# A change to a kernel

A Trainium2 kernel in raw Bass. Each change is traced through the code before it is run; then its result is given, and at the end why.

## The inputs

From the reference program:

~~~python
D_MODEL = 1024
BATCH = 1
SEQ = 1024
DEPTH = 2
DEC_BATCH = 8
DEC_SEQ = 4
PAST_LEN = 4096
PAGE_SIZE = 128
N_MIXERS = 2
N_ATTN_LAYERS = (DEPTH + 1) // 2
N_MLSTM_LAYERS = DEPTH // 2
N_META = 16
EPS = 1e-6
ATT_HEADS = 16
ATT_KV_HEADS = 4
ATT_GROUP = ATT_HEADS // ATT_KV_HEADS
ATT_HEAD_DIM = D_MODEL // ATT_HEADS
WINDOW = 128
ATT_BLOCK = 128
NUM_BUCKETS = 32
MAX_DISTANCE = 128
ML_HEADS = 4
ML_DK = (D_MODEL // 2) // ML_HEADS
ML_DV = D_MODEL // ML_HEADS
ML_CHUNK = 64
GATE_SOFTCAP = 15.0
D_FF = 4 * D_MODEL
kernel_name = "hybrid_swa_sink_mlstm_decoder_step"
~~~

The reference program's inputs, by name, type and shape:

~~~text
x_prompt: float32 [1, 1024, 1024]
x_sample: float32 [8, 4, 1024]
cache_k: float32 [1, 8, 128, 4, 64]
cache_v: float32 [1, 8, 128, 4, 64]
state_C: float32 [1, 8, 4, 128, 256]
state_n: float32 [1, 8, 4, 128]
state_m: float32 [1, 8, 4]
meta_tokens: float32 [16, 1024]
rel_table: float32 [32, 16]
norm_mix: float32 [2, 1024]
norm_mlp: float32 [2, 1024]
attn_w_qkv: float32 [1, 1024, 1536]
attn_q_norm: float32 [1, 64]
attn_k_norm: float32 [1, 64]
attn_sinks: float32 [1, 16]
attn_w_o: float32 [1, 1024, 1024]
mlstm_w_in: float32 [1, 1024, 3072]
mlstm_w_gate: float32 [1, 1024, 8]
mlstm_b_gate: float32 [1, 8]
mlstm_out_norm: float32 [1, 1024]
mlstm_w_out: float32 [1, 1024, 1024]
mlp_w_up: float32 [2, 1024, 4096]
mlp_w_down: float32 [2, 4096, 1024]
~~~

## The kernel

This version passes the check below. Parts that the changes do not touch are left out, as marked.

~~~python
from contextlib import ExitStack
import numpy as np
import concourse.bass as bass
from concourse import mybir
F32 = mybir.dt.float32
F32R = mybir.dt.float32r
ACT = mybir.ActivationFunctionType
ALU = mybir.AluOpType
AX = mybir.AxisListType.X
P = 128
D = 1024
KC = D // P
SEQ, META, NB, NS = 1024, 16, 8, 4
SAMPLE = NB * NS
BLK = 128
NBLK = SEQ // BLK
# ... lines 17 to 22 left out
TILES = NBLK + 1
LAST = SAMPLE + META
EPS = 1e-6
QH, KH, HD, WIN = 16, 4, 64, 128
# ... lines 27 to 122 left out
def build(nc, a, out, scratch):
    with ExitStack() as ctx:
        R0 = 16512
        R1 = R0 + 37024
# ... lines 127 to 129 left out
        WHI = RAW + 16384
        WLO = WHI + 16384
        R4 = WLO + 16384
        BUF = 4320
        R5 = R4 + 2 * BUF + 1088
# ... lines 135 to 139 left out
        def at(name, offset, shape, dt=F32):
            return nc.alloc_sbuf_tensor_at(name, shape, dt, offset=offset)
# ... lines 142 to 173 left out
        bias = at("bias", R0 + 8608 + 9216, [P, QH, 2 * BLK])
# ... lines 175 to 182 left out
        sinks = at("sinks", at_c + 160, [P, QH])
        nsinks = at("nsinks", at_c + 224, [P, QH])
# ... lines 185 to 199 left out
        def sem(name):
            return ctx.enter_context(nc.semaphore(name))
# ... lines 202 to 208 left out
        out_ready = sem("out_ready")
        out_free = sem("out_free")
# ... lines 211 to 215 left out
        qk_sum, qk_ln, qk_rstd, qk_normed = sem("qk_sum"), sem("qk_ln"), sem("qk_rstd"), sem("qk_normed")
# ... lines 217 to 253 left out
        V_LAST = 11
# ... lines 255 to 307 left out
        def norm_hi_act(act, m, f, x, h_hi):
            t = norm_cols(m)
            nc.scalar.activation(h_hi[:, f, t], x[:, f, t], ACT.Copy,
                                 scale=gains[:, gain_of[m], f:f + 1]).then_inc(norm_hi, 1)
# ... lines 312 to 383 left out
        def norm_rstd_act(act, m):
            r, w = (rstd1(), TG1) if m == 3 else (rstd[:, :, :], TG)
            acc_hi_act(act, m)
            for g in range(3):
                act.wait_ge(norm_summed, 3 * m + g + 1)
                nc.scalar.activation(r[:, g, :], ps[:, norm_bank(m, g), 0:w], ACT.Ln, scale=1.0 / D,
                                     bias=eps[:, 0:1]).then_inc(norm_ln, 1)
            act.wait_ge(norm_ln, 3 * m + 3)
            nc.scalar.activation(r, r, ACT.Exp, scale=-0.5).then_inc(norm_rstd, 1)
        def times_rstd(dst, n, scale=1.0, rows=slice(0, P), w=TG):
# ... lines 394 to 591 left out
        def first_units_dve(dve):
# ... lines 593 to 619 left out
            dve.wait_ge(out_ready, 2)
# ... lines 621 to 661 left out
        def v_edge_pool(pool, half):
            if half:
                pool.wait_ge(vt_ready, 3)
                pool.wait_ge(out_free, V_LAST + 1)
            else:
                pool.wait_ge(out_free, 1)
# ... lines 668 to 676 left out
        def qkv_side_pe(pe, u, g):
# ... lines 678 to 683 left out
            if u >= V_UNITS:
# ... lines 685 to 687 left out
                nc.tensor.matmul(o, head_ones_r[:, :], hsq_lo[:, g * TG:g * TG + TG], start=False, stop=True
                                 ).then_inc(qk_sum, 1)
            else:
                pe.wait_ge(out_free, u + 1)
# ... lines 692 to 703 left out
        def qkv_side_act(act, u, groups=range(3)):
            for g in groups:
                s = 3 * (u - V_UNITS) + g
                act.wait_ge(qk_sum, s + 1)
# ... lines 708 to 711 left out
                nc.scalar.activation(head_rstd[:, g, :], ps[:, side_bank(3 * u + g), 0:TG], ACT.Ln,
                                     scale=1.0 / HD, bias=eps[:, 0:1]).then_inc(qk_ln, 1)
# ... lines 714 to 716 left out
        def qkv_act(act):
            for u in range(1, 12):
# ... lines 719 to 726 left out
                if V_UNITS <= u < V_LAST:
                    act.wait_ge(out_free, u + 1)
                    if u > V_UNITS:
                        act.wait_ge(qk_sum, 3 * (u - V_UNITS))
# ... lines 731 to 755 left out
        def qkv_dve(dve):
            for u in range(2, 12):
# ... lines 758 to 763 left out
                dve.wait_ge(out_ready, u + 1)
                if u == V_LAST:
                    dve.wait_ge(qk_normed, 3 * (V_LAST - V_UNITS))
# ... lines 767 to 802 left out
        def v_cross(sp, gp):
            if gp == 0:
                sp.wait_ge(v_taken, 3)
                sp.wait_ge(t_done, 2)
# ... lines 807 to 829 left out
        line = at("line", R0 + 35232, [QH, LINE])
        s_bias = at("s_bias", R1, [P, WIN + NS])
# ... lines 832 to 838 left out
        def head_of(step, k):
            return 8 * (step // 2) + 4 * (k % 2) + 2 * (step % 2) + k // 2
# ... lines 841 to 846 left out
        def bias_read(sp):
# ... lines 848 to 850 left out
            for p0 in range(0, P, COPIES):
                c0, e0, e_src = (0, 3 * HD, 0) if p0 < HD else (HD, 0, 3 * HD)
                for to, src, w in ((c0, c0, 3 * HD), (e0, e_src, HD)):
                    sp.dma_start(bias[p0:p0 + COPIES, :, to:to + w],
                                 line_src(BLK - 1 - p0 + src, [[LINE - 1, COPIES], [BLK * LINE, QH], [1, w]])
                                 ).then_inc(att_in, 16)
        NG = 4 * TILES
        P_BUFS = 4
# ... lines 859 to 878 stand in the diff
        def p_buf(n):
# ... lines 880 to 896 stand in the diff
            return 4 * step + 2 * (k % 2) + k // 2
        def main_at(k):
            return HD * (k % 2)
        def edge_at(k):
            return BLK * (1 - k % 2)
        def scores_of(n, k):
            return ps[:, 2 * (n % 2) + k % 2, 2 * BLK * (k // 2):2 * BLK * (k // 2) + SEEN]
        def bias_of(n, step, k):
            h = head_of(step, k)
            if n % TILES == 0:
                return bias[0:META, h, BLK:BLK + META]
            return bias[:, h, 0:SEEN] if k % 2 else bias[:, h, HD:HD + SEEN]
        def block_of(n):
            step, b = divmod(n, TILES)
            return (COL_M, META, step, b) if b == 0 else (BLK * (b - 1), BLK, step, b)
# ... lines 912 to 914 left out
        def att_block_scores_pe(n):
            qc, nq, step, b = block_of(n)
            gp, ip = divmod(step, 2)
            for i in range(2):
                for half, par, to, kc, w in ((0, 1, 0, -BLK, SEEN), (1, 0, 0, -HD, SEEN), (1, 1, HD, -HD, BLK),
                                             (0, 0, 0, -HD, BLK), (1, 1, 0, HD, HD), (0, 0, BLK, -BLK, HD)):
                    rows, qs = slice(HD * par, HD * par + HD), slice(HD * half, HD * half + HD)
                    last = nc.tensor.matmul(scores_of(n, 2 * i + par)[qs, to:to + w],
                                            q[rows, 4 * gp + 2 * ip + i, qc:qc + BLK][:, qs],
                                            kn[rows, gp, qc + kc:qc + kc + w], start=True, stop=True)
            return last
        def att_scores_pe(pe, n):
            qc, nq, step, b = block_of(n)
            gp, ip = divmod(step, 2)
            if n == 1:
                pe.wait_ge(pool_made, 4)
            if n >= 2:
                pe.wait_ge(s_taken, n - 1)
            if b >= 2:
                att_block_scores_pe(n).then_inc(s_done, 1)
                return
            for k in range(4):
                rows = slice(HD * (k % 2), HD * (k % 2) + HD)
                lhsT = q[rows, 4 * gp + 2 * ip + k // 2, qc:qc + nq]
                if b == 0:
                    last = nc.tensor.matmul(scores_of(n, k)[0:nq, 0:nq], lhsT, kn[rows, gp, qc:qc + nq],
# ... lines 941 to 943 left out
                if b == 1:
                    nc.tensor.matmul(o[:, 0:HD - META], ones[rows, :], unseen[rows, 0:HD - META], start=True, stop=True)
                    nc.tensor.matmul(o[:, HD - META:HD], lhsT, kn[rows, gp, COL_M:COL_M + META], start=True, stop=True)
                    nc.tensor.matmul(o[:, HD:BLK], lhsT, kn[rows, gp, qc:qc + HD], start=True, stop=True)
            if b:
                for half, kc in enumerate((qc - BLK, qc + HD)):
                    for k in range(4):
# ... lines 951 to 955 left out
                        else:
                            last = nc.tensor.matmul(o, q[rows, 4 * gp + 2 * ip + k // 2, qc:qc + BLK][:, qs],
                                                    kn[rows, gp, kc:kc + HD], start=True, stop=True)
            last.then_inc(s_done, 1)
        def att_transpose_pe(pe, n):
            qc, nq, step, b = block_of(n)
            pe.wait_ge(prob_ready, n + 1)
            if n >= 1:
                pe.wait_ge(pT_ready, n)
            for k in range(4):
                pr = prob_of(n, k)
                if b:
                    pr = pr[:, main_at(k):main_at(k) + BLK]
                last = nc.tensor.transpose(ps[0:nq, 4, BLK * k:BLK * k + nq], pr, ident[0:nq, 0:nq])
            if n == 1:
# ... lines 971 to 977 stand in the diff
            qc, nq, step, b = block_of(n)
            gp, ip = divmod(step, 2)
            if n >= 2:
                pe.wait_ge(o_taken, n - 1)
            turns_pe(pe, n)
            if n == 0:
                pe.wait_ge(vmeta_done, 1)
            if n == 2 * TILES:
# ... lines 986 to 992 left out
        def att_own_values_pe(n):
            qc, nq, step, b = block_of(n)
            gp = step // 2
# ... lines 996 to 1002 left out
        def att_edge_values_pe(n):
            qc, nq, step, b = block_of(n)
            gp = step // 2
            o, edge = outs_of(n), probT_of(n)[:, 4 * BLK:6 * BLK].rearrange("p (i s) -> p i s", i=2)
            if b == 0:
                own = probT_of(n)[0:nq, 0:4 * BLK].rearrange("p (k s) -> p k s", k=4)
                for par in range(2):
                    cols = slice((2 * gp + par) * HD, (2 * gp + par) * HD + HD)
                    last = nc.tensor.matmul(o[HD * par:HD * par + HD, :, 0:nq], v_meta[:, cols], own[:, par:4:2, 0:nq],
# ... lines 1012 to 1030 left out
        def att_first_pe(pe, i):
            if i == 0:
                pe.wait_ge(out_free, V_LAST)
# ... lines 1034 to 1045 left out
        def att_pe(pe):
            for n in range(2, NG + 6, 2):
                if 6 <= n < NG + LAG:
                    att_transpose_pe(pe, n - 4)
                if n == NG:
                    turn_k_pe(pe, 0)
                    turn_k_pe(pe, 1)
                if n == NG + 2:
                    sample_scores_pe(pe)
                if n < NG:
# ... lines 1056 to 1062 left out
                if 6 <= n < NG + LAG:
                    att_transpose_pe(pe, n - 3)
                if n >= 4:
                    att_pair_values_pe(pe, [j for j in (n - 5, n - 4) if 0 <= j < NG])
                if n == NG:
                    turn_k_pe(pe, 2)
                    turn_k_pe(pe, 3)
        def att_softmax_dve(dve, n):
            qc, nq, step, b = block_of(n)
            b3 = p_buf(n)
            st = stat[0:nq, b3, :, :]
            dve.wait_ge(s_done, n + 1)
            if n >= P_BUFS:
                dve.wait_ge(t_done, n - P_BUFS + 1)
            if n == 2:
                dve.wait_ge(qk_sum, 30)
            if n == P_BUFS:
                dve.wait_ge(out_ready, V_LAST + 1)
            if n == P_BUFS + 1:
                dve.wait_ge(out_free, V_LAST + 1)
            w = SEEN if b else META
            for k in range(4):
                last = nc.vector.tensor_tensor_reduce(
                    out=prob_of(n, k), in0=scores_of(n, k)[0:nq, 0:w], in1=bias_of(n, step, k), scale=-1.0,
# ... lines 1087 to 1127 stand in the diff
            qc, nq, step, b = block_of(n)
            act.wait_ge(t_done, n + 1)
            if n >= 3:
                act.wait_ge(pv_done, n - 2)
            if b:
                src, dst = ps[:, 4:6, :].rearrange("p b s -> p (b s)")[:, 0:6 * BLK], probT_of(n)
            else:
                src = ps[0:nq, 4, :].rearrange("p (k s) -> p k s", k=4)[:, :, 0:nq]
                dst = probT_of(n)[0:nq, 0:4 * BLK].rearrange("p (k s) -> p k s", k=4)[:, :, 0:nq]
            nc.scalar.activation(dst, src, ACT.Copy).then_inc(pT_ready, 1)
        def o_views(n):
            qc, nq, step, b = block_of(n)
            gp, ip = divmod(step, 2)
            c = 4 * gp + 2 * ip
            src = ps[:, 6 + n % 2, 0:2 * BLK].rearrange("p (i s) -> p i s", i=2)[:, :, 0:nq]
            return src, o_hi[:, c:c + 2, qc:qc + nq], o_lo[:, c:c + 2, qc:qc + nq]
        def att_o_dve(dve, n):
# ... lines 1145 to 1149 left out
            nc.vector.tensor_tensor(lo, src, hi.bitcast(F32), ALU.subtract).then_inc(o_taken, 1)
        def att_first_act(act):
            qkv_side_act(act, V_LAST - 1, (0,))
            att_exp_act(act, 0)
            qkv_side_act(act, V_LAST - 1, (1,))
            att_exp_act(act, 1)
            qkv_side_act(act, V_LAST - 1, (2,))
        def att_act(act):
            for n in range(READY + 1, NG + LAG):
                if n == 3:
                    att_pT_act(act, 0)
                    att_exp_act(act, 2)
# ... lines 1162 to 1165 left out
                if 3 < n <= NG:
                    att_exp_act(act, n - 1)
                if n == NG + 1:
# ... lines 1169 to 1224 left out
        def sample_loads(sp):
            sp.wait_ge(out_ready, 12)
# ... lines 1227 to 1233 left out
        def clear_spread_pool(pool):
            pool.wait_ge(out_ready, 12)
            nc.gpsimd.memset(q_big[:, :, :, :], 0.0).then_inc(q_spread, 1)
        def spread_dve(dve, g):
            if g == 0:
                dve.wait_ge(out_ready, 12)
# ... lines 1240 to 1247 left out
        def turn_k_pe(pe, j):
            if j == 0:
                pe.wait_ge(kc_in, 64)
                pe.wait_ge(s_taken, NG - 1)
# ... lines 1252 to 1266 left out
        def sample_bias_pool(pool, part):
            if part == 0:
                pool.wait_ge(kc_in, 64)
                pool.wait_ge(s_taken, 2 * TILES)
# ... lines 1271 to 1282 left out
        def sample_scores_pe(pe):
            pe.wait_ge(s_taken, NG)
# ... lines 1285 to 1296 left out
        def sample_softmax_dve(dve):
# ... lines 1298 to 1300 left out
            for t in range(4):
                nc.vector.tensor_tensor_reduce(
                    out=s_prob[:, t, :], in0=sc[:, t, :], in1=sb_new[:, t, :], scale=-1.0, scalar=s_sink[:, 1:2],
                    op0=ALU.add, op1=ALU.min, accum_out=s_stat[:, 1, t:t + 1]).then_inc(ss_dve, 1)
# ... lines 1305 to 1307 left out
        def sample_exp_act(act):
            act.wait_ge(ss_dve, 5)
            for t in range(4):
                nc.scalar.activation(s_prob[:, t, :], s_prob[:, t, :], ACT.Exp, scale=-1.0, bias=s_stat[:, 1, t:t + 1],
                                     accum_out=s_stat[:, 3, t:t + 1])
            nc.scalar.activation(s_stat[:, 4, :], s_stat[:, 2, :], ACT.Exp).then_inc(ss_exp, 1)
        def sample_scale_dve(dve):
            dve.wait_ge(ss_exp, 1)
            nc.vector.tensor_tensor(s_stat[:, 3, :], s_stat[:, 3, :], s_stat[:, 4, :], ALU.add).then_inc(ss_dve, 1)
# ... lines 1317 to 1367 left out
        def add_x_dve(dve, n, f, x, m):
            dve.wait_ge(out_ready, n + 1)
            view, w = (grp1, TG1) if m == 3 else (grp, TG)
            nc.vector.tensor_tensor(view(x[:, f, :]), view(x[:, f, :]), ps[:, out_banks(n):out_banks(n) + 3, 0:w],
                                    ALU.add).then_inc(out_free, 1)
        x_back = x_in[0:KC]
        def reload_x(sp):
            sp.wait_ge(s_taken, NG)
# ... lines 1376 to 1392 left out
        def wo_pe(pe):
            pe.wait_ge(w_lo_ready, U_WO + 1)
            pe.wait_ge(o_taken, NG - TILES + 4)
            group_pe(pe, U_WO, N_WO, 0, o_hi, o_lo, TG)
            pe.wait_ge(o_taken, NG - TILES + 7)
            group_pe(pe, U_WO, N_WO, 1, o_hi, o_lo, TG)
            pe.wait_ge(o_taken, NG)
# ... lines 1400 to 1406 left out
            group_pe(pe, U_WO, N_WO, 2, o_hi, o_lo, TG).then_inc(out_ready, 1)
            group_pe(pe, U_WO + 1, N_WO + 1, 2, o_hi, o_lo, TG).then_inc(out_ready, 1)
            for c in range(2, KC):
                pe_unit(pe, U_WO + c, N_WO + c, o_hi, o_lo, taken=o_lo_read if c == KC - 1 else None)
        def project_act(act, u0, n0, m, x, h_hi):
            for c in range(KC):
                split_hi_static(act, u0 + c + AHEAD)
                act.wait_ge(out_free, n0 + c + 1)
                norm_act(act, m, c, x, h_hi)
        def project_dve(dve, u0, n0, m, x, h_hi, h_lo):
            for c in range(KC):
                split_lo_static(dve, u0 + c + AHEAD)
                if c >= 2:
                    norm_acc_dve(dve, m, c - 1)
                if c == KC - 1:
                    first_norm_lo_dve(dve, m, x, h_hi, h_lo, o_lo_read, 1)
                dve.wait_ge(x_back[c], 32)
# ... lines 1424 to 1430 stand in the diff
        def since(name, layer, count):
            return count + (SHARED.get(name, NG) + layer * PER_LAYER[name])
        def mlp_cols(layer):
            return (slice(0, T), TG, grp) if layer == 0 else (slice(0, COL_M), TG1, grp1)
        def half_cols(layer):
            return (T if layer == 0 else COL_M) // 2
        def mlp_rstd(layer):
            return rstd[:, :, :] if layer == 0 else rstd1()
# ... lines 1439 to 1475 left out
        def mlp_slice_sp(sp, layer, i, entry):
# ... lines 1477 to 1485 left out
            else:
                sp.wait_ge(ring_lo_ready, since("ring_lo_ready", layer, i * EVENTS + (E_M0 + NPROD - EVENTS)))
            load_unit(2, 2 * P)
            if not entry:
                sp.wait_ge(ring_lo_ready, since("ring_lo_ready", layer, i * EVENTS))
            load_unit(3, 3 * P)
            sp.wait_ge(ring_lo_ready, since("ring_lo_ready", layer, i * EVENTS + (E_J2 + 1)))
            load_unit(0, 4 * P)
            sp.wait_ge(ring_lo_ready, since("ring_lo_ready", layer, i * EVENTS + (E_J3 + 1)))
            load_pair(0)
            sp.wait_ge(ring_lo_ready, since("ring_lo_ready", layer, i * EVENTS + (E_J0 + 1)))
            load_pair(1)
            sp.wait_ge(ring_lo_ready, since("ring_lo_ready", layer, i * EVENTS + (E_M0 + M_OF["P3", 0] + 1)))
            load_pair(2)
            sp.wait_ge(ring_lo_ready, since("ring_lo_ready", layer, i * EVENTS + (E_M0 + M_OF["P3", 1] + 1)))
            load_pair(3)
            sp.wait_ge(ring_lo_ready, since("ring_lo_ready", layer, i * EVENTS + (E_M0 + M_OF["P3", 2] + 1)))
            load_unit(1, 5 * P)
        def mlp_sp(sp, layer, u0):
# ... lines 1505 to 1513 left out
            sp.wait_ge(ring_lo_ready, since("ring_lo_ready", layer, i * EVENTS - 1))
            sp.dma_start(raw_unit8(2), up[:, :, 512 * i + 256:512 * i + 384]).then_inc(ring_in[0], 16)
            sp.wait_ge(ring_lo_ready, since("ring_lo_ready", layer, i * EVENTS))
            sp.dma_start(raw_unit8(3), up[:, :, 512 * i + 384:512 * i + 512]).then_inc(ring_in[1], 16)
            sp.wait_ge(prod, since("prod", layer, STRASSEN * NPROD))
# ... lines 1519 to 1537 left out
        def prod_hi(act, layer, i, m):
# ... lines 1539 to 1544 left out
            if m < 3:
                act.wait_ge(up_ready, since("up_ready", layer, i * 4 + 3))
            elif m < 7:
                act.wait_ge(up_ready, since("up_ready", layer, i * 4 + 4))
            elif m < RING:
                act.wait_ge(up_ready, since("up_ready", layer, i * 4 + 5))
            else:
                act.wait_ge(prod, since("prod", layer, i * NPROD + (m - RING + 1)))
            nc.scalar.activation(ring_prod(m)[0], raw_block(p, kh, fh), ACT.Copy).then_inc(ring_hi_ready, 1)
        def prod_lo(dve, layer, i, m):
# ... lines 1555 to 1558 left out
            nc.vector.tensor_tensor(lo, raw_block(p, kh, fh), hi.bitcast(F32), ALU.subtract
                                    ).then_inc(ring_lo_ready, 1)
        def weight_sum_pool(pool, layer, i, p, n):
# ... lines 1562 to 1567 left out
            elif n == 1:
                pool.wait_ge(ring_lo_ready, since("ring_lo_ready", layer, split_of("P7")))
                nc.gpsimd.tensor_tensor(a21, a22, a21, ALU.subtract).then_inc(w_sum, 1)
            elif n == 2:
                pool.wait_ge(ring_lo_ready, since("ring_lo_ready", layer, split_of("P1")))
                pool.wait_ge(w_sum, since("w_sum", layer, i * 16 + (4 * p + 2)))
                nc.gpsimd.tensor_tensor(a11, a11, a21, ALU.add).then_inc(w_sum, 1)
            else:
                pool.wait_ge(ring_lo_ready, since("ring_lo_ready", layer, split_of("P2")))
# ... lines 1577 to 1584 left out
        def factor_hi(act, layer, i, idx, f, entry):
            if f in T_OF:
                act.wait_ge(t_made, since("t_made", layer, i * 8 + (4 * idx + T_OF[f] + 1)))
            elif f == 0:
                act.wait_ge(act_sqd, since("act_sqd", layer, i * 4 + (2 * idx + 1)))
                if idx == 0 and not entry:
                    act.wait_ge(prod, since("prod", layer, i * NPROD))
# ... lines 1592 to 1595 left out
        def factor_lo(dve, layer, i, idx, f):
            h = half_cols(layer)
            dve.wait_ge(fac_hi, since("fac_hi", layer, i * NFAC + (FAC_OF[idx, f] + 1)))
            nc.vector.tensor_tensor(f_lo[:, f, idx, 0:h], factor_src(layer, f), f_hi[:, f, idx, 0:h].bitcast(F32),
                                    ALU.subtract).then_inc(fac_lo, 1)
        def t_pool(pool, layer, i, idx, n):
# ... lines 1602 to 1604 left out
            if n == 0:
                pool.wait_ge(fac_lo, since("fac_lo", layer, split_of(0)))
# ... lines 1607 to 1611 left out
            elif n == 2:
                pool.wait_ge(fac_lo, since("fac_lo", layer, split_of(1)))
                nc.gpsimd.tensor_tensor(a1, b2, a1, ALU.subtract).then_inc(t_made, 1)
            else:
                pool.wait_ge(fac_lo, since("fac_lo", layer, split_of(2)))
# ... lines 1617 to 1636 left out
        def square_act(act, layer, i, j):
            t = mlp_cols(layer)[0]
            act.wait_ge(up_taken, since("up_taken", layer, i * 4 + (j + 1)))
            nc.scalar.activation(act_sq[j % 2][:, t], act_sq[j % 2][:, t], ACT.Square).then_inc(act_sqd, 1)
        def relu_dve(dve, layer, i, j, split=None):
            _, w, view = mlp_cols(layer)
            b = up_banks(layer, j)
            dve.wait_ge(up_ready, since("up_ready", layer, i * 4 + (j + 1)))
            if split is not None:
                dve.wait_ge(fac_lo, since("fac_lo", layer, split))
            nc.vector.scalar_tensor_tensor(out=view(act_sq[j % 2][:, :]), in0=ps[:, b:b + 3, 0:w], scalar=0.0,
                                           in1=mlp_rstd(layer), op0=ALU.max, op1=ALU.mult
                                           ).then_inc(up_taken, 1)
        def add_dve(dve, layer, i, m, x):
# ... lines 1651 to 1655 left out
            dve.wait_ge(prod, since("prod", layer, i * NPROD + (m + 1)))
            if before:
                dve.wait_ge(added, since("added", layer, i * NPROD + (before[-1] + 1)))
            o = x[:, 2 * p + fh, h * th:h * th + h].rearrange("p (g n) -> p g n", g=2)
            nc.vector.tensor_tensor(o, o, ps[:, b:b + 2, 0:h // 2], ALU.add).then_inc(added, 1)
        def mlp_slice_act(act, layer, i, entry):
            if entry:
                act.wait_ge(up_ready, since("up_ready", layer, 1))
            else:
                act.wait_ge(prod, since("prod", layer, i * NPROD - (NPROD - 25)))
# ... lines 1666 to 1671 left out
            act.wait_ge(up_ready, since("up_ready", layer, i * 4 + 2))
# ... lines 1673 to 1765 left out
        def mlp_dve(dve, layer, u0, n0, x, prefetch, norm=None, takes=None, units=8):
# ... lines 1767 to 1774 left out
            for j in range(4):
                sq_of = act_sq[0]
                if j:
# ... lines 1778 to 1780 left out
                    dve.wait_ge(up_taken, since("up_taken", layer, 4 * i + j + 1))
# ... lines 1782 to 1791 left out
            for j in range(4, units):
                if j < prefetch:
                    split_down_lo(dve, u0 + j + AHEAD)
                for o in (2 * j - 8, 2 * j - 7):
                    n = n0 + o
                    dve.wait_ge(out_ready, n + 1)
                    nc.vector.tensor_tensor(view(x[:, o, :]), view(x[:, o, :]),
                                            ps[:, out_banks(n):out_banks(n) + 3, 0:w], ALU.add
                                            ).then_inc(out_free, 1)
# ... lines 1801 to 1812 left out
        def first_up_pe(pe, layer, u0, n0, h_hi, h_lo):
# ... lines 1814 to 1816 left out
            pe.wait_ge(out_free, n0 - 1)
# ... lines 1818 to 1826 left out
            last.then_inc(up_ready, 1)
# ... lines 1828 to 1838 left out
        def up_pe(pe, layer, j, hi, lo, weights, between=None):
# ... lines 1840 to 1845 left out
            last.then_inc(up_ready, 1)
        def ring_weights(j):
            return lambda k: ring_w(UNIT_SLOTS[j % 4][k // 2], k % 2)
        def product_pe(pe, layer, i, m):
# ... lines 1850 to 1853 left out
            pe.wait_ge(ring_lo_ready, since("ring_lo_ready", layer, i * EVENTS + (E_M0 + m + 1)))
            if earlier in M_OF:
                pe.wait_ge(added, since("added", layer, i * NPROD + (M_OF[earlier] + 1)))
            if m < 7:
                pe.wait_ge(fac_lo, since("fac_lo", layer, i * NFAC + (FAC_OF[1, f] + 1)))
            if m == 0:
                pe.wait_ge(up_taken, since("up_taken", layer, i * 4 + 4))
            elif name == "P2" and p == 0:
                pe.wait_ge(up_taken, since("up_taken", layer, i * 4 + 5))
# ... lines 1863 to 1866 left out
            last.then_inc(prod, 1)
        def last_product_pe(pe, layer, i):
            product_pe(pe, layer, i, NPROD - 1)
        def mlp_slice_pe(pe, layer, u0, n0, i, hi, lo, entry):
            if entry:
                pe.wait_ge(w_lo_ready, u0 + 2)
                pe.wait_ge(out_free, n0)
# ... lines 1874 to 1876 left out
                pe.wait_ge(up_taken, since("up_taken", layer, 1))
            else:
                pe.wait_ge(ring_lo_ready, since("ring_lo_ready", layer, i * EVENTS))
                pe.wait_ge(added, since("added", layer, i * NPROD + (M_OF["P2", PAIRS - 1] + 1 - NPROD)))
                up_pe(pe, layer, 1, hi, lo, ring_weights(1), lambda: last_product_pe(pe, layer, i - 1))
                pe.wait_ge(added, since("added", layer, i * NPROD))
            pe.wait_ge(ring_lo_ready, since("ring_lo_ready", layer, i * EVENTS + (E_J2 + 1)))
            up_pe(pe, layer, 2, hi, lo, ring_weights(2))
            pe.wait_ge(ring_lo_ready, since("ring_lo_ready", layer, i * EVENTS + (E_J3 + 1)))
            pe.wait_ge(up_taken, since("up_taken", layer, i * 4 + 2))
            up_pe(pe, layer, 3, hi, lo, ring_weights(3))
            pe.wait_ge(ring_lo_ready, since("ring_lo_ready", layer, i * EVENTS + (E_J0 + 1)))
            pe.wait_ge(up_taken, since("up_taken", layer, i * 4 + 3))
# ... lines 1890 to 1892 left out
        def mlp_pe(pe, layer, u0, n0, hi, lo, turns=None, units=8):
# ... lines 1894 to 1898 left out
            pe.wait_ge(ring_lo_ready, since("ring_lo_ready", layer, i * EVENTS))
            pe.wait_ge(added, since("added", layer, i * NPROD + (M_OF["P2", PAIRS - 1] + 1 - NPROD)))
            up_pe(pe, layer, 1, hi, lo, ring_weights(1), lambda: last_product_pe(pe, layer, i - 1))
            pe.wait_ge(added, since("added", layer, i * NPROD))
# ... lines 1903 to 1905 left out
            pe.wait_ge(up_taken, since("up_taken", layer, 4 * i + 2))
            up_pe(pe, layer, 3, hi, lo, ring_weights(3))
            downs_pe(pe, layer, u0, n0, turns, units)
        def downs_pe(pe, layer, u0, n0, turns, units):
            _, w, _ = mlp_cols(layer)
            ups = 4 * layer
            for j in range(4, units):
                pe.wait_ge(w_lo_ready, u0 + j + 1)
                slot = (u0 + j) % 4
                for c in range(2):
                    o = 2 * (j - 4) + c
                    if o < 2:
                        pe.wait_ge(up_taken, since("up_taken", layer, 4 * STRASSEN + 3 + o))
                    else:
                        pe.wait_ge(out_free, n0 + o - 1)
# ... lines 1921 to 1936 left out
                    last.then_inc(out_ready, 1)
# ... lines 1938 to 1981 left out
        n_rows = at("n_rows", R0 + 34368 + 1024, [NB * MH + MH, P])
        n_cols = at("n_cols", R0 + 34368 + 1536, [P, NB * MH + MH])
# ... lines 1984 to 2014 left out
             "bc_free", "kT_ready", "st_ready", "dm_ready", "decay_ready", "sw_ready", "kts_ready", "qs_ready",
             "num_ready", "dd_step", "sq_ready", "z_ready", "ln_z", "r_ready", "ytok_ready", "yT_ready", "y_ready",
             "yhi_ready", "ylo_ready", "cup_ready", "c_new"))
        (s_in, s_mm, s_masked, s_decay, s_prep, s_n0, qz_ready, c0_in, s_num, s_sq, s_max, s_z, s_ln, s_r, s_y,
         s_turned, s_gated, s_hi, s_lo) = (sem(s) for s in (
             "s_in", "s_mm", "s_masked", "s_decay", "s_prep", "s_n0", "qz_ready", "c0_in", "s_num", "s_sq", "s_max",
             "s_z", "s_ln", "s_r", "s_y", "s_turned", "s_gated", "s_hi", "s_lo"))
        sm_kb, sm_cup, sm_c, sm_n, n_t, n_out, c_out = (sem(s) for s in (
# ... lines 2023 to 2029 stand in the diff
            pool.dma_start(scratch["x1"], x[:, :, :]).then_inc(x1_saved, 16)
            pool.wait_ge(x1_saved, 16)
            pool.wait_ge(norm_lo, part_base(3))
            pool.wait_ge(norm_sq, sq_base(3))
            pool.wait_ge(out_ready, N_IN + 1)
            pool.dma_start(keep[:, :], a["keep"]).then_inc(keep_in, 16)
            pool.dma_start(m0[:, :], a["state_m"][0].rearrange("b h -> h b"),
                           allow_slow_non_contiguous=True).then_inc(keep_in, 16)
        def gates_pe(pe):
            n = N_IN
            pe.wait_ge(wg_gained, 1)
            for k in range(KC):
                pe.wait_ge(out_free, n if k == KC - 1 else n - 1)
# ... lines 2043 to 2045 left out
            last.then_inc(out_ready, 1)
# ... lines 2047 to 2049 left out
        def gates_act1(act):
            act.wait_ge(gate_dve, 1)
            act.wait_ge(out_free, N_IN + 1)
            nc.scalar.activation(t_if[:, :], t_if[:, :], ACT.Tanh, scale=1.0 / CAP, bias=bg15[:, 0:1]
# ... lines 2054 to 2056 left out
            nc.scalar.activation(t_f[:, :], t_f[:, :], ACT.Exp, scale=-CAP).then_inc(gate_act, 1)
            act.wait_ge(gate_act, 2)
            nc.scalar.activation(t_f[:, :], t_f[:, :], ACT.Ln, bias=1.0).then_inc(gate_act, 1)
        def gates_dve(dve):
            dve.wait_ge(out_ready, N_IN + 1)
# ... lines 2062 to 2070 left out
            last.then_inc(out_free, 1)
        def gates_dve2(dve):
            step = [1]
            def do(ins):
                step[0] += 1
                ins.then_inc(gate_dve, 1)
                dve.wait_ge(gate_dve, step[0])
# ... lines 2078 to 2110 left out
        def gates_act2(act):
            act.wait_ge(gate_dve, GATE_STEPS)
            nc.scalar.activation(rows_m[64:64 + MH, 0:T], m_prev[:, 0:T], ACT.Exp)
            nc.scalar.activation(rows_m[96:96 + MH, 0:T], m_abs[:, 0:T], ACT.Exp, scale=-1.0).then_inc(gate_act, 1)
# ... lines 2115 to 2129 left out
        def mlast_load(sp):
            sp.wait_ge(rows_out, 64)
            sp.wait_ge(out_ready, N_IN + 1)
            sp.dma_start(mlast[SAMPLE:LAST, :].unsqueeze(2), line_src(T - 1, [[0, META], [TP, MH], [1, 1]]),
                         allow_slow_non_contiguous=True).then_inc(mlast_in, 16)
        def s_loads(sp):
            sp.wait_ge(rows_out, 64)
            sp.wait_ge(out_ready, N_IN + 1)
# ... lines 2138 to 2148 left out
        def bc_load(pool, c):
            if c == 1:
                pool.wait_ge(out_ready, N_OUT - 1)
            elif c == 2:
                pool.wait_ge(og_out, 16 * (KC - 1))
            elif c == 4:
                pool.wait_ge(out_ready, N_OUT)
# ... lines 2156 to 2161 left out
        def cols_load(sp, tiles):
            sp.wait_ge(rows_out, 64)
            sp.wait_ge(out_ready, N_IN + 1)
# ... lines 2165 to 2172 left out
        def in_side_pe(pe, vc, g):
# ... lines 2174 to 2178 left out
            pe.wait_ge(out_free, N_IN + 1 + 8 + vc + 1)
# ... lines 2180 to 2187 left out
        def s_prep_pe(pe):
            pe.wait_ge(out_free, N_IN + 1 + 8)
# ... lines 2190 to 2202 left out
        def s_mask_dve(dve):
            dve.wait_ge(s_in, 16 * 5)
            nc.vector.tensor_tensor(sc[:, 1:2], sc[:, 1:2], sc[:, 1:2], ALU.mult)
            nc.vector.tensor_tensor(dec_s[:, :], dec_s[:, :], own_causal, ALU.add).then_inc(s_masked, 1)
        def s_decay_act(act):
            act.wait_ge(s_masked, 1)
            nc.scalar.activation(dec_s[:, :], dec_s[:, :], ACT.Exp, bias=sc[:, 0:1]).then_inc(s_decay, 1)
        def s_prep_dve(dve):
# ... lines 2211 to 2214 left out
            dve.wait_ge(sk_step, SK_STEP + 1)
            nc.vector.tensor_tensor_reduce(out=k_f_junk[:, :], in0=dec_s[:, NS - 1:SAMPLE:NS], in1=own_batch[:, :],
                                           scale=1.0, scalar=0.0, op0=ALU.mult, op1=ALU.add,
                                           accum_out=k_weight[:, 0:1]).then_inc(sk_step, 1)
            dve.wait_ge(sk_step, SK_STEP + 2)
# ... lines 2220 to 2247 left out
        def in_act(act):
            for c in range(24):
# ... lines 2250 to 2260 left out
                if c >= 16:
                    act.wait_ge(out_free, N_IN + c + 2)
# ... lines 2263 to 2402 left out
        def qs_pool(pool, c):
# ... lines 2404 to 2408 left out
            qc = qk[:, 0:MH, BLK * (c - 1):BLK * c]
# ... lines 2410 to 2518 left out
        def wk0_act(act):
            act.wait_ge(cols_in, 16 * TILES)
            act.wait_ge(mlast_in, 16)
            for h in range(MH):
                last = nc.scalar.activation(wk0[SAMPLE:LAST, h:h + 1], mlast[SAMPLE:LAST, h:h + 1], ACT.Exp,
                                            bias=colv[SAMPLE:LAST, NBLK, h:h + 1])
# ... lines 2525 to 2533 left out
        def squares_act(act, c):
# ... lines 2535 to 2537 left out
            for i, h in enumerate(heads_of(c)):
                act.wait_ge(num_ready, 4 * (c - 1) + i + 1)
                nc.scalar.activation(y_tok[:, h, :], ps[:, h, 0:DV], ACT.Square, scale=DV ** -0.5,
                                     accum_out=yst[:, 2, h:h + 1])
# ... lines 2542 to 2743 left out
        def out_dve(dve):
# ... lines 2745 to 2758 left out
            dve.wait_ge(out_ready, N_OUT + KC)
            last_norm_lo_dve(dve, 3, x2, h_hi2, h_lo2)
        NORM3_AT = ((), (), (0,), (1,), (2,), (3, 4), (5,), (6,), (7,))
        def out_act(act):
            for c in range(KC + 1):
                if c < KC:
                    split_hi_static(act, U_OUT + c + AHEAD)
                for f in NORM3_AT[c]:
                    act.wait_ge(out_free, N_OUT + f + 1)
                    if f == 0:
                        act.wait_ge(sk_lo, SK_LO + 3)
# ... lines 2770 to 2804 left out
        def y_turn_pe(pe, i):
# ... lines 2806 to 2811 left out
            elif i < Y_PAIR:
                t = i - Y_HALF
                if t == 0:
                    pe.wait_ge(out_free, Y_OUTS - 2)
# ... lines 2816 to 2818 left out
            else:
                if i == Y_PAIR:
                    pe.wait_ge(out_free, Y_OUTS)
# ... lines 2822 to 2830 left out
        def tokens_pe(pe):
            pe.wait_ge(w_lo_ready, U_END)
            slot = (U_END - 1) % 4
            for d, t in enumerate(Y_TOKENS):
                pe.wait_ge(out_free, Y_OUTS - 1 if d < 3 else Y_OUTS + d - 2)
# ... lines 2836 to 2842 left out
                last.then_inc(out_ready, 1)
# ... lines 2844 to 2884 left out
        def tokens_dve(dve):
            dve.wait_ge(y_act, 5)
            for d, t in enumerate(Y_TOKENS):
                rows = slice(0, P) if t < NBLK else slice(P - SAMPLE, P)
                o = y_st[rows, t, 768:D]
                dve.wait_ge(out_ready, Y_OUTS + d + 1)
                nc.vector.tensor_tensor(o, o, ps[rows, token_bank(d), 0:256], ALU.add).then_inc(out_free, 1)
# ... lines 2892 to 2899 left out
        def y_store(sp):
# ... lines 2901 to 2905 left out
            for d, t in enumerate(Y_TOKENS):
# ... lines 2907 to 2909 left out
                sp.wait_ge(out_free, Y_OUTS + d + 1)
# ... lines 2911 to 2972 left out
            y_store(sp)
        @block.gpsimd
        def _(pool):
            nc.gpsimd.memset(rel_ext[BUCKETS:BUCKETS + 1, :], 1.0).then_inc(pool_made, 1)
            pool.wait_ge(pool_made, 1)
            nc.gpsimd.memset(diag[:, NBLK * P:TP], 0.0).then_inc(pool_made, 1)
            bias_pool(pool)
            diag_pool(pool)
# ... lines 2981 to 2992 stand in the diff
                    clear_spread_pool(pool)
                if n == 3:
                    v_edge_pool(pool, 1)
                if BUILD_AT <= n < BUILD_AT + 2 + NB:
                    sample_bias_pool(pool, n - BUILD_AT)
            mlp_pool(pool, 0)
            gates_pool(pool)
            f_rows_pool(pool)
# ... lines 3001 to 3096 left out
~~~

## The check

Each version is built for the chip and then run in the instruction-level simulator with its race detector on. The run must end, and the outputs must be finite and agree with the reference within bounds. A version can fail by a data race, a semaphore race, a deadlock, NaN or inf, wrong values, a read of memory that it has not written, or a refusal by the build. The simulator fills memory that was never written with NaN and refuses most reads of bytes that still belong to an earlier tile.

## Change 1, to the kernel above

~~~diff
--- before.py
+++ after.py
@@ -859,20 +859,20 @@
         LAG, READY = 4, 2
         SPREAD_AT, BUILD_AT = NG // 2, NG // 2 + 4
         SEEN = BLK + HD
-        prob = [at(f"prob{i}", (R4, R4 + 4096, R5, R1 + 29216)[i], [P, 4 * SEEN]) for i in range(P_BUFS)]
+        ROW, ROW_M = SEEN + 1, META + 1
+        prob = [at(f"prob{i}", (R4, R4 + 4096, R5, R1 + 29216)[i], [P, 4 * ROW]) for i in range(P_BUFS)]
         probT = [at(f"probT{i}", o, [P, 6 * BLK]) for i, o in enumerate(
             (WHI + 4096 * (10 % 4), WHI + 4096 * (11 % 4), WLO + 4096 * (11 % 4)))]
-        prob_m = at("prob_m", R0 + 36768, [META, 4, META])
-        prob_1 = at("prob_1", WLO + 4096 * (10 % 4), [P, 4 * SEEN])
+        prob_m = at("prob_m", R0 + 35488, [META, 4, ROW_M])
+        prob_1 = at("prob_1", WLO + 4096 * (10 % 4), [P, 4 * ROW])
         v_nat = at("v_nat", WLO + 4096 * (10 % 4), [P, 2, NBLK, HD])
         unseen = at("unseen", R0 + 35232, [P, HD])
         at_s = at_c + 352 + 2048
         stat = at("stat", at_s, [P, P_BUFS, 5, 4])
-        esink = at("esink", at_s + 320, [P, P_BUFS, 4])
         o_hi = at("o_hi", R3, [P, KC, TP], F32R)
         o_lo = at("o_lo", R2, [P, KC, TP], F32R)
         s_done, s_taken = sem("s_done"), sem("s_taken")
-        logit_done, exp_done = sem("logit_done"), sem("exp_done")
+        sink_set, exp_done = sem("sink_set"), sem("exp_done")
         den_done, rden_done, prob_ready = sem("den_done"), sem("rden_done"), sem("prob_ready")
         t_done, pT_ready, pv_done = sem("t_done"), sem("pT_ready"), sem("pv_done")
         o_hi_done, o_taken, vmeta_done = sem("o_hi_done"), sem("o_taken"), sem("vmeta_done")
@@ -880,17 +880,20 @@
             return (3, 2, 0, 1)[n % P_BUFS]
         def prob_all(n):
             return prob_1 if n == 1 else prob[p_buf(n)]
-        def prob_of(n, k):
-            if n % TILES == 0:
-                return (prob_m if n == 0 else prob[p_buf(n)][0:META, 0:4 * META].rearrange("p (k s) -> p k s", k=4)
-                        )[:, k, :]
-            return prob_all(n)[:, SEEN * k:SEEN * k + SEEN]
         def probs_of(n):
             if n == 0:
                 return prob_m[:, :, :]
             if n % TILES == 0:
-                return prob[p_buf(n)][0:META, 0:4 * META].rearrange("p (k s) -> p k s", k=4)
+                return prob[p_buf(n)][0:META, 0:4 * ROW_M].rearrange("p (k s) -> p k s", k=4)
             return prob_all(n)[:, :].rearrange("p (k s) -> p k s", k=4)
+        def row_of(n, k):
+            return probs_of(n)[:, k, :]
+        def prob_of(n, k):
+            at_0 = 1 - k % 2
+            return row_of(n, k)[:, at_0:at_0 + (SEEN if n % TILES else META)]
+        def sinks_of(n):
+            w = ROW if n % TILES else ROW_M
+            return probs_of(n).rearrange("p (i a) s -> p i (a s)", i=2)[:, :, 0:2 * w:2 * w - 1]
         def probT_of(n):
             return probT[n % 3][:, :]
         def sink_at(step, k):
@@ -971,7 +974,7 @@
                 pe.wait_ge(out_free, V_LAST + 1)
             if b:
                 for i in range(2):
-                    e = 2 * SEEN * i + BLK
+                    e = 2 * ROW * i + 1 + BLK
                     last = nc.tensor.transpose(ps[:, 5, BLK * i:BLK * i + BLK], prob_all(n)[:, e:e + BLK], ident)
             last.then_inc(t_done, 1)
         def att_values_ready_pe(pe, n):
@@ -1087,41 +1090,35 @@
                     scalar=nsinks[0:nq, sink_at(step, k):sink_at(step, k) + 1], op0=ALU.add, op1=ALU.min,
                     accum_out=st[:, 1, k:k + 1])
             last.then_inc(s_taken, 1)
-        def att_logit_pool(pool, n):
+        def att_sink_pool(pool, n):
+            qc, nq, step, b = block_of(n)
+            if n == 0:
+                pool.wait_ge(out_free, 1)
+            if n >= P_BUFS:
+                pool.wait_ge(t_done, n - P_BUFS + 1)
+            nc.gpsimd.tensor_copy(sinks_of(n), nsinks[0:nq, 4 * step:4 * step + 4].rearrange("p (a i) -> p i a", a=2)
+                                  ).then_inc(sink_set, 1)
+        def att_exp_act(act, n):
             qc, nq, step, b = block_of(n)
             st = stat[0:nq, p_buf(n), :, :]
-            pool.wait_ge(s_taken, n + 1)
-            logit, least = (st[:, j, :].rearrange("p (i a) -> p i a", i=2) for j in (2, 1))
-            nc.gpsimd.tensor_tensor(logit, sinks[0:nq, 4 * step:4 * step + 4].rearrange("p (a i) -> p i a", a=2), least, ALU.add
-                                    ).then_inc(logit_done, 1)
-        def att_exp_act(act, n):
-            qc, nq, step, b = block_of(n)
-            b3 = p_buf(n)
-            st = stat[0:nq, b3, :, :]
             act.wait_ge(s_taken, n + 1)
+            act.wait_ge(sink_set, n + 1)
             for k in range(4):
-                pr = prob_of(n, k)
-                nc.scalar.activation(pr, pr, ACT.Exp, scale=-1.0, bias=st[:, 1, k:k + 1],
-                                     accum_out=st[:, 3, k:k + 1])
-            act.wait_ge(logit_done, n + 1)
-            nc.scalar.activation(esink[0:nq, b3, :], st[:, 2, :], ACT.Exp).then_inc(exp_done, 1)
-        def att_den_pool(pool, n):
-            nq = block_of(n)[1]
-            b3 = p_buf(n)
-            st = stat[0:nq, b3, :, :]
-            pool.wait_ge(exp_done, n + 1)
-            nc.gpsimd.tensor_tensor(st[:, 3, :], st[:, 3, :], esink[0:nq, b3, :], ALU.add).then_inc(den_done, 1)
+                pr = row_of(n, k)
+                last = nc.scalar.activation(pr, pr, ACT.Exp, scale=-1.0, bias=st[:, 1, k:k + 1],
+                                            accum_out=st[:, 3, k:k + 1])
+            last.then_inc(exp_done, 1)
         def att_den_dve(dve, n):
             nq = block_of(n)[1]
             st = stat[0:nq, p_buf(n), :, :]
-            dve.wait_ge(den_done, n + 1)
+            dve.wait_ge(exp_done, n + 1)
             nc.vector.reciprocal(st[:, 4, :], st[:, 3, :]).then_inc(rden_done, 1)
         def att_scale_pool(pool, n):
             qc, nq, step, b = block_of(n)
             b3 = p_buf(n)
             pool.wait_ge(rden_done, n + 1)
             pr = probs_of(n)
-            w = SEEN if b else META
+            w = ROW if b else ROW_M
             nc.gpsimd.tensor_tensor(pr, pr, stat[0:nq, b3, 4, :].unsqueeze(2).to_broadcast([nq, 4, w]),
                                     ALU.mult).then_inc(prob_ready, 1)
         def att_pT_act(act, n):
@@ -1424,7 +1421,7 @@
                 add_x_dve(dve, n0 + c, c, x, m)
             dve.wait_ge(out_ready, n0 + KC)
             last_norm_lo_dve(dve, m, x, h_hi, h_lo)
-        up_ready, prod, up_taken, added, fac_lo, ring_lo_ready = s_done, t_done, s_taken, o_taken, logit_done, rden_done
+        up_ready, prod, up_taken, added, fac_lo, ring_lo_ready = s_done, t_done, s_taken, o_taken, sink_set, rden_done
         act_sqd, fac_hi, ring_hi_ready, t_made, w_sum = exp_done, pT_ready, qk_rstd, prob_ready, sb_built
         ring_in = [kc_in, att_in]
         SHARED = {"ring_hi_ready": 3 * (V_LAST - V_UNITS), "w_sum": 2 + NB, "ring_in0": 64, "ring_in1": 16 * 16 + 64}
@@ -2023,7 +2020,7 @@
             "sm_kb", "sm_cup", "sm_c", "sm_n", "n_t", "n_out", "c_out"))
         c0_out = [sem(f"c0_out{i}") for i in range(4)]
         sk_step, sk_out, sk_in, sk_hi, sk_lo = den_done, line_out, const_in, ss_exp, ss_dve
-        SK_STEP, SK_OUT, SK_HI, SK_LO = NG, 16, 1, 8
+        SK_STEP, SK_OUT, SK_HI, SK_LO = 0, 16, 1, 8
         x2_in = x_in[0:KC]
         def gates_pool(pool):
             pool.wait_ge(out_free, N_IN)
@@ -2981,12 +2978,10 @@
             v_edge_pool(pool, 0)
             unseen_pool(pool)
             for n in range(NG + 1):
-                if n:
-                    att_den_pool(pool, n - 1)
                 if n == 2:
                     att_scale_pool(pool, 1)
                 if n < NG:
-                    att_logit_pool(pool, n)
+                    att_sink_pool(pool, n)
                 if n and n != 2:
                     att_scale_pool(pool, n - 1)
                 if n == 2:
~~~

### Trace

1. The hunks, in order.
- Declarations: `ROW = SEEN + 1 = 193`, `ROW_M = 17`. Each `prob` buffer and `prob_1` grow from 3072 to 3088 bytes per partition. `prob_m` moves from R0+36768 to R0+35488 and is 272 bytes. `esink` goes, and `logit_done` becomes `sink_set`.
- Views: `row_of` is the whole row, `prob_of` the logits inside it, `sinks_of` the sink columns.
- `att_transpose_pe`: the edge offset becomes `2 * ROW * i + 1 + BLK`.
- `att_logit_pool` and `att_den_pool` are removed; `att_sink_pool` is added. The exponential covers the whole row, and the reciprocal waits `exp_done`.
- `fac_lo` is aliased to `sink_set`. `SK_STEP` becomes 0.
- Pool loop: `att_den_pool` is dropped, and `att_sink_pool(pool, n)` stands where the logit stood.

2. Geometry. For even k, `at_0` is 1, so logits fill columns 1..192 and the sink is column 0. For odd k, logits fill 0..191 and the sink is column 192. `0:2 * w:2 * w - 1` with w=193 gives flat indices 0 and 385 of a pair: row 2i column 0, row 2i+1 column 192. With w=17 it gives 0 and 33. The even row's edge starts at 1+128=129 and ends at 193, where the odd row's 64 edge columns begin. The slice at `e` is therefore 128 contiguous columns, as the transpose needs.

3. Arithmetic. The stored logit is negated (`scale=-1.0`) and `st[:, 1]` is the minimum over negated logits and `nsinks`. The exponential with scale -1 turns a stored `nsinks`, taken by its name as the negated sink, into exp(sink - max), and the accumulator adds it to the denominator. `"p (a i) -> p i a"` matches `4 * step + 2 * (k % 2) + k // 2` with a=k%2, i=k//2. The old separate sink exponential is replaced exactly. The GpSimd copy has only SBUF operands, so it is legal.

4. Counters. `sink_set` rises once per n, 36 in all, so `SHARED.get(name, NG)` still holds for `fac_lo`. `exp_done` still rises 36 times. `den_done` now has no attention increments, so `SK_STEP = 0` is its right base. These close.

5. Could the new pool waits deadlock? `att_sink_pool(4)` waits `t_done` 1, and transpose 0 needs `prob_ready` 1, which pool gave at n=1. A later trip, n=20, waits `t_done` 17, which needs scale(16), done at pool trip 17. The last trip that calls `att_sink_pool`, n=35, waits `t_done` 32 and scale(31) came at trip 32. No cycle appears in the printed lines.

6. `prob_m` at R0+35488..35760 begins where `unseen` (64 floats at R0+35232) ends, and may lie on the tail of `line`, which starts at R0+35232. `unseen_pool` already overwrites the start of `line` on this queue before the loop, so its wait on the read of `line`, if present, serves the sink copy too. Its body is left out. No fault is shown here.

7. Which bytes does the sink copy write first, and who used them before? Formerly the first writer of each probability buffer was `att_softmax_dve`, behind `dve.wait_ge(s_done, n + 1)` and the special waits at n=2, 4 and 5. Now pool is a writer too, and its own waits are only `out_free` 1 at n=0 and `t_done` from n=4.
- n=4, buffer `prob[3]`, and n=5, buffer `prob[2]`: by then pool has run `clear_spread_pool` (`out_ready` 12) at n=2 and `v_edge_pool(pool, 1)` (`out_free` 12) at n=3. These match the DVE's waits. Closed.
- n=3, `prob[1]`: the `out_ready` 12 wait has passed. The PE order of the side sums is left out.
- n=2, `prob[0]` at R4: `att_scale_pool(1)` precedes it, which leads back through exp(1) to `att_first_act`. There `qkv_side_act(..., (1,))` has waited `qk_sum` 29, not the 30 that the DVE awaits at n=2. Whether another edge covers the last sum depends on unprinted PE and DVE order. Possible fault, not certain.

8. n=1. `prob_all(1)` is `prob_1` at `WLO + 4096 * (10 % 4)`, that is WLO+8192. The slot formula `(u0 + j) % 4` and the expression `10 % 4` name this as the low-part weight slot of unit 10, and so also of units 2 and 6. The old writer of `prob_1` was softmax(1), behind `s_done` 2, hence behind PE's scores; `att_first_pe` opens with `pe.wait_ge(out_free, V_LAST)`, which is 11, when units 0 to 10 have been taken.

9. Pool's path to the new write: `bias_pool`, `diag_pool`, `v_edge_pool(pool, 0)` with `out_free` 1, `unseen_pool`, then trip 0 with `att_sink_pool(0)` (`out_free` 1 again), then trip 1. In trip 1, `if n == 2` is false, and `att_sink_pool(pool, 1)` runs before `att_scale_pool(pool, 0)`. For n=1 neither `if n == 0` nor `if n >= P_BUFS` applies. The copy writes floats 0, 385, 386 and 771 on all 128 partitions at WLO+8192 with no wait of its own.

10. Is any late wait inherited? The previous code's `pool.wait_ge(s_taken, n + 1)` was removed with the logit. Trip 0 calls no scale, because `if n and n != 2` fails. `unseen_pool` has its body left out, but its memory has to do with `line` and the scores' padding, and `v_edge_pool(0)` before it needs just one freed unit. In the printed lines the strongest pool wait is thus `out_free` 1, while units up to 10 still have to pass through the slot.

11. The conflict: with `out_free` at 1, weight splitting on another engine writes slot 2 for units 6 and 10, and PE reads it for these units. Neither unit's use is ordered with pool's copy. If pool is early, a later split also overwrites the sinks, so the exponential of block 1 would read weight residue. The Trainium skill's architecture page says engines run independently and that unsynchronised access to the same memory is a hazard. ACT's `sink_set` wait orders the exponential after the copy, but orders nothing before the copy.

12. Weighing. Layout, arithmetic, counters and deadlock close. The sink copy at n=1 into the weight slot is unordered on the printed lines; n=2 is a weaker second instance. Wrong values would follow, but the detector meets the unordered accesses first. The forecast is a data race on `prob_1`'s bytes.

Verdict before the run: it fails with a data race (chance of passing: 8 in 100).

### Result

The version read memory that it had not written, or went out of bounds.

~~~text
RuntimeError: Attempt to read data for sbuf tensor w_lo_60 (id: 17) accessed memory that's potentially conflicting with
  - prob_1_113 (line 141, 
~~~

## Trying a fix

Steps 8 to 11 found this fault: the refused read of `w_lo_60` meets `prob_1_113`, which sits at `WLO + 4096 * (10 % 4)`; the message is cut after line 141. Step 7's weaker case at n=2, `prob[0]` without the `qk_sum` 30 wait, is the same slip. A repair must order every first use of a buffer.

~~~diff
--- before.py
+++ after.py
@@ -1097,4 +1097,6 @@
             if n >= P_BUFS:
                 pool.wait_ge(t_done, n - P_BUFS + 1)
+            else:
+                pool.wait_ge(s_taken, n + 1)
             nc.gpsimd.tensor_copy(sinks_of(n), nsinks[0:nq, 4 * step:4 * step + 4].rearrange("p (a i) -> p i a", a=2)
                                   ).then_inc(sink_set, 1)
~~~

For n below 4 the copy now follows softmax(n), and so its `s_done` wait and, at n=2, `qk_sum` 30. The removed logit waited for the same `s_taken` count at the same place in the Pool loop, so no new cycle should arise. Blocks 4 and 5 keep step 7's waits. What remains open is memory: the wider buffers and the moved `prob_m` may touch a tensor declared in left-out lines. That risk is moderate. Chance of passing: 79 in 100.

The patched version passed the check.

The run confirms that ordering Pool's first copies ends the refused read; the patched version was not run on a chip. The patch cures the fault but orders more than is needed: for n below 4 the copy follows softmax(n), whose logit columns it does not touch, so that overlap is given up. The try calls the case at n = 2 the same slip; that stays a possibility, since no run had it alone. The forecast's doubt about memory brought no failure here.

## Why change 1 failed

The cause is that Pool's sink copy at n = 1 is not ordered after the last use of the low-part weight slot under `prob_1`; the simulator refused the read of `w_lo_60` that met those bytes. Before the change, softmax(1) was the first writer, behind `s_done` 2, and Pool's logit waited `s_taken`, so on the printed lines, with the `out_free` 11 that opens `att_first_pe`, no write to `prob_1` came before the last use of the weights.

A chip would be exposed too: the architecture page calls unsynchronised access to the same memory a real hazard. Sinks could replace weights, or weights the sinks.

The trace in hindsight. Steps 8 to 11 reached the cause. The slip is in step 12, "the detector meets the unordered accesses first". It assumed, without a check, that the race detector reports before the simulator's ownership test. The check text names that refusal, and step 11 already had weight reads and sink writes meeting in one place under two tensor names, so the trace could have forecast it.

Step 7's 29 rests on `V_UNITS` being 1, which is not printed; it fits if the 30 awaited at n = 2 is the full count `3 * (V_LAST - V_UNITS)`. The patched version orders the copy at n = 2 through `s_taken` 3, which follows the DVE's `qk_sum` 30. Its closings for n = 4 and 5 rest on the `out_ready` 12 and `out_free` 12 that Pool has waited for by then. The run that passed does not test them alone, because Pool has there also waited for `s_taken` 4 at n = 3.

To carry over. When a change gives an overlaid buffer a new first writer on another engine, check that its write is ordered, by its own waits or a chain of them, after the last use of the bytes by their earlier owner; the old first writer's waits do not carry over by themselves, and other waits that give the same order serve as well. Where the overlay has two tensor names, expect the simulator's ownership refusal as well as a race report.
